# A change to a kernel

A Trainium2 kernel in raw Bass. Each change is traced through the code before it is run; then its result is given, and at the end why.

## The inputs

From the reference program:

~~~python
D_MODEL = 2048
BATCH = 1
SEQ = 256
DEPTH = 2
HEAD_DIM = 64
A_Q_HEADS = D_MODEL // (2 * HEAD_DIM)
A_KV_HEADS = 2
A_WINDOW = 128
B_HEADS = D_MODEL // (2 * HEAD_DIM)
C_HEADS = D_MODEL // HEAD_DIM
C_PAIRS = ((128, 1), (512, 4), (2048, 16))
BLOCK = 128
D_FF = ((8 * D_MODEL // 3 + 255) // 256) * 256
N_EVEN = (DEPTH + 1) // 2
N_ODD = DEPTH // 2
EVEN_IN = (A_Q_HEADS + 2 * A_KV_HEADS + 3 * B_HEADS) * HEAD_DIM
EVEN_OUT = (A_Q_HEADS + B_HEADS) * HEAD_DIM
ODD_IN = 3 * C_HEADS * HEAD_DIM
ODD_OUT = C_HEADS * HEAD_DIM
RMS_EPS = 1e-6
kernel_name = 'hybrid_swa_sink_stickbreak_dilated'
_drawn_inputs = setup_inputs
def setup_inputs(seed: int = 0) -> dict:
    key = jax.random.key(seed)
    ks = jax.random.split(key, 15)
    def normal(k, shape, scale):
        return jax.random.normal(k, shape, jnp.float32) * scale
    out_scale = (2.0 * DEPTH) ** -0.5
    return {
        'x': normal(ks[0], (BATCH, SEQ, D_MODEL), 1.0),
        'attn_norm': 1.0 + normal(ks[1], (DEPTH, D_MODEL), 0.1),
        'ffn_norm': 1.0 + normal(ks[2], (DEPTH, D_MODEL), 0.1),
        'even_w_in': normal(ks[3], (N_EVEN, D_MODEL, EVEN_IN), D_MODEL ** -0.5),
        'even_q_norm': 1.0 + normal(ks[4], (N_EVEN, HEAD_DIM), 0.1),
        'even_k_norm': 1.0 + normal(ks[5], (N_EVEN, HEAD_DIM), 0.1),
        'even_sinks': normal(ks[6], (N_EVEN, A_Q_HEADS), 0.5),
        'even_w_out': normal(ks[7], (N_EVEN, EVEN_OUT, D_MODEL), EVEN_OUT ** -0.5 * out_scale),
        'odd_w_in': normal(ks[8], (N_ODD, D_MODEL, ODD_IN), D_MODEL ** -0.5),
        'odd_q_norm': 1.0 + normal(ks[9], (N_ODD, HEAD_DIM), 0.1),
        'odd_k_norm': 1.0 + normal(ks[10], (N_ODD, HEAD_DIM), 0.1),
        'odd_w_out': normal(ks[11], (N_ODD, ODD_OUT, D_MODEL), ODD_OUT ** -0.5 * out_scale),
        'ffn_w_gate': normal(ks[12], (DEPTH, D_MODEL, D_FF), D_MODEL ** -0.5),
        'ffn_w_up': normal(ks[13], (DEPTH, D_MODEL, D_FF), D_MODEL ** -0.5),
        'ffn_w_down': normal(ks[14], (DEPTH, D_FF, D_MODEL), D_FF ** -0.5 * out_scale),
    }
def setup_inputs(seed=0):
    import zlib
    import numpy as np
    out = dict(_drawn_inputs(seed))
    spreads = {}
    factors = {'even_q_norm': 6.21,
     'even_k_norm': 5.646,
     'even_sinks': 23.683,
     'odd_q_norm': 4.162,
     'odd_k_norm': 4.096}
    for name, (base, spread) in spreads.items():
        noise = np.random.default_rng([zlib.crc32(name.encode()), seed]).standard_normal(out[name].shape)
        drawn = base * np.exp(spread * noise) if base else spread * noise
        out[name] = __import__('jax').numpy.asarray(drawn.astype(out[name].dtype))
    for name, factor in factors.items():
        out[name] = (out[name] * factor).astype(out[name].dtype)
    return out
~~~

## The kernel

This version passes the check below. Parts that the changes do not touch are left out, as marked.

~~~python
from contextlib import ExitStack, contextmanager
import numpy as np
import concourse.bass as bass
from concourse import mybir
F32 = mybir.dt.float32
F32R = mybir.dt.float32r
U16 = mybir.dt.uint16
ALU = mybir.AluOpType
ACT = mybir.ActivationFunctionType
AX_X = mybir.AxisListType.X
P = 128
HD = 64
GROUP = 8
NB = 512
CHUNK = 4 * NB
HALF = CHUNK // 2
RAW = 4
SPLIT = 4
AHEAD = 3
# ... lines 20 to 24 left out
PARTS = {"seven": ("two", "one", "sums_a", "sums_b"), "eight": ("pair", "pair"), "last": ("first", "second")}
SPOTS = tuple((k, i) for k, of in enumerate(BLOCK) for i in range(len(PARTS[of])))
STARTS = tuple(SPOTS.index((k, 0)) for k in range(len(BLOCK)))
RING = tuple(p for p, (k, _) in enumerate(SPOTS) if k not in ADDED)
FIRST_K = 5
FIRST_SPOT = STARTS[FIRST_K]
SEVENS = tuple(k for k, of in enumerate(BLOCK) if of == "seven")
# ... lines 32 to 51 left out
DOWN = tuple(tuple(tuple("seven" if q in at else "last" if (p, q) == (1, DOWN_PAIRS - 1) else "eight"
                         for q in range(DOWN_PAIRS)) for p, at in enumerate(passes)) for passes in DOWN_SEVENS)
# ... lines 54 to 61 left out
def splits_of_block():
    high, low, whole = {}, {}, len(SPOTS)
    for i, p in enumerate(RING):
# ... lines 65 to 79 left out
class Count:
# ... lines 81 to 84 left out
    def value(self, more=0, unit=1):
        at = (self.c + more) * unit
        return at if self.i is None else self.i * (self.per * unit) + at
    def slot(self, ring, more=0):
        assert self.per % ring == 0
        return (self.c + more) % ring
    def turn(self, ring, more=0, plus=0, unit=1):
        at = ((self.c + more) // ring + plus) * unit
        return at if self.i is None else self.i * (self.per // ring * unit) + at
class Counts:
    def __init__(self):
# ... lines 96 to 108 left out
        self.ring = Count()
# ... lines 110 to 123 left out
        self.kt = Count()
        self.sets = [Count(), Count()]
    @contextmanager
    def loop(self, eng, rounds, sets=(0, 0), **per):
        known = {"half": self.half, "chunk": self.chunk, "made": self.made, "raw": self.raw, "up": self.up,
                 "sums": self.sums, "mix": self.mix, "silu": self.silu, "direct": self.direct, "norm": self.norm, "qkT": self.qkT, "pair": self.pair,
                 "hT": self.hT, "kt": self.kt, "ring": self.ring, "negated": self.negated, "lows": self.lows}
# ... lines 131 to 140 left out
def steps_at(slots, k):
    at, pairs, lag = slots
    visit, later = [], []
    for i, t in enumerate(at):
# ... lines 145 to 160 left out
def steps_a(t):
# ... lines 162 to 166 left out
    for j, (at, merge) in enumerate(CHAINS_A):
        out += chain_steps(j, t, at, merge)
    return out
def steps_c(g, t, last):
# ... lines 171 to 179 left out
    for i, (chain, merge) in enumerate(zip((1, 5, second, second + 3), (6, 9, second + 5, second + 8))):
        out += chain_steps(at + i, t, chain, merge)
    return out
def make_constants(n_a, n_c):
# ... lines 184 to 191 left out
    parts = {
# ... lines 193 to 202 left out
    return np.concatenate([v.astype(np.float32) for v in parts.values()], 1), \
        {n: v.shape[1] for n, v in parts.items()}, bias.astype(np.float32)
def decoder_kernel(nc, widths, x_in, attn_norm, ffn_norm, even_w_in, even_q_norm, even_k_norm, even_sinks,
                   even_w_out, odd_w_in, odd_q_norm, odd_k_norm, odd_w_out, w_gate, w_up, w_down,
                   consts, bias_in, out):
    _, SEQ, D = x_in.shape
    FF = w_gate.shape[2]
    MT = SEQ // P
    KT = D // P
    JB = D // NB
# ... lines 213 to 221 left out
    for name, width in widths.items():
        OFF[name] = at
        at += width
# ... lines 225 to 232 left out
    with ExitStack() as ctx:
        def sb(name, shape, dt, stack=ctx):
            return stack.enter_context(nc.sbuf_tensor(name, shape, dt))
        def sem(name):
            return ctx.enter_context(nc.semaphore(name))
        sb("to_2k", [P, 480], F32)
        raw = sb("raw", [P, RAW, CHUNK], F32)
        w_hi = sb("w_hi", [P, SPLIT, HALF], F32R)
        w_lo = sb("w_lo", [P, SPLIT, HALF], F32R)
# ... lines 242 to 306 left out
        acc_all = ctx.enter_context(nc.psum_tensor("acc", [P, 4, NB], F32))
        acc = [acc_all[:, i, :] for i in range(4)]
        work_all = ctx.enter_context(nc.psum_tensor("work", [P, 4, NB], F32))
        work = [work_all[:, i, :] for i in range(4)]
        one_g, six, five = acc[0], acc[2], acc[3]
        four = acc[1]
# ... lines 313 to 327 left out
        hi_ready = sem("hi_ready")
        lo_ready = sem("lo_ready")
        half_used = sem("half_used")
# ... lines 331 to 385 left out
        def xT_banks(j, pair):
            return (work[0:2], work[2:4], acc[0:2], acc[2:4])[j % 2 if pair is None else pair]
# ... lines 388 to 408 left out
        def split_views(kind, s, r):
# ... lines 410 to 414 left out
            if kind in ("first", "second"):
                at = 1 - ("first", "second").index(kind)
# ... lines 417 to 421 left out
        def split_over(n, kind):
            n.made.c += 1
            raw_halves = {"plain": 1, "pair": 1, "first": 1, "second": 1, "one": 2}.get(kind, 0)
# ... lines 425 to 432 left out
        def walk(eng, e):
# ... lines 434 to 436 left out
            def half(hi="plain", lo="plain", **what):
                e.half(hi=hi, lo=lo, **what)
                if what.get("by_dma") is None:
                    n.spots.append(n.half.c)
                    n.ring.c += 1
                elif what["by_dma"]:
                    n.lows.c += 1
                n.half.c += 1
            def evacuate(dst, acc_set, pairs=0):
                e.evacuate(dst, acc_set, pairs)
                n.sets[acc_set].c += 1
            def xT(gain, j, needs=None, pair=None):
                e.xT(gain, j, needs, pair)
# ... lines 450 to 464 left out
            def qkT(src, dst, gain, gone=0):
                e.qkT(src, dst, gain, gone)
                n.qkT.c += 1
            def attend(slots, k, kind, kt0, layer_c=None, kv=None):
                steps = steps_a(k) if kind == "soft" else [step + (0,) for step in steps_at(slots, k)]
                for what, j, gone, scored in steps:
                    e.attend(what, j, gone, kind, kt0, layer_c, kv, scored)
                if k == slots[0][-1] + 1:
                    n.pair.c += sum(v is not None for v in slots[1])
            def nat_words(src, plain=False):
                e.nat_words(src, plain)
                n.turn.c += 1
            def attend_c(g, t):
                if g >= 0:
                    for what, j, gone, scored in steps_c(g, t, g == CG - 1):
                        e.attend(what, j, gone, "soft", 0, None, None, scored)
                    if t == 0:
                        e.nat_merge(kT, 1, n.turn.c, n.pair.c + 4 * g)
                    if t == 1:
                        evacuate(v_nat, g % 2, 4 * g)
                if g < CG - 1:
                    if t in (9, 18):
                        norm_a(q_nat if t == 9 else k_nat)
                    if t in (11, 20):
                        norm_b(q_nat if t == 11 else k_nat)
                    if t in (12, 21):
                        nat_words(q_nat if t == 12 else k_nat)
                    if t in (15, 17):
                        e.nat_merge(qT, t // 17, n.turn.c, n.pair.c + 4 * (g + 1))
                    if t == 20:
                        e.nat_scale(qk_gain[:, 2:3], n.turn.c)
                    if t == 23:
                        e.nat_merge(kT, 0, n.turn.c, n.pair.c + 4 * (g + 1))
            def needed(x0, k):
                return (first_lo, 1) if x0 + k == 0 else (xT_ready, x0 + k // 2 + 1)
            def block(acc_set, src=(xT_hi, xT_lo), extra=None, first=False, added=None, then=AHEAD * ("plain",)):
                x0 = n.xT.c // JB * JB if n.xT.c % JB else n.xT.c - JB
                for k in range(8):
# ... lines 503 to 509 stand in the diff
                e.residual(banks)
                n.x.c += 1
            def down_residual(j, behind=0):
                e.down_residual(j, behind)
                n.x.c += 1
            def mix(i, out=None, since=None):
                e.mix(i, out, i + 1 if since is None else since)
                if i == 5:
                    n.sets[1].c += 1
                if out and i >= 7:
                    n.x.c += 1
                if i == 7 and not out:
                    n.sets[1].c += 1
                    n.silu.c += 1
                if i == (8 if out else 7):
                    n.mix.c += 1
            def rms(step):
                if 0 <= step < JB:
                    e.squares(step, n.x.c - JB + step + 1)
                if step == JB:
                    e.rms()
                    n.rms.c += 1
            def stick(t):
                attend(VISITS_B, t, "stick", NA // 2)
                for i, (words, merges, scale, src, dst, scored) in enumerate(TURNS_B):
                    if t in merges:
                        (e.nat_merge if dst is qT else e.key_merge)(dst, merges.index(t), i + 2, scored)
                    if t == scale:
                        e.nat_scale(HD ** -0.5, i + 2)
                    if t == words:
                        nat_words(src, True)
            def x_words(j):
                e.x_words(j)
                n.x_turn.c += 1
            def x_take(gain, j, turn):
                e.x_take(gain, j, turn)
                n.xT.c += 1
            def out_projection(gain, kind):
                src = (oT_hi, oT_lo)
# ... lines 549 to 551 left out
                for j in range(JB):
                    for cc in range(last):
                        half(src=src, kts=(2 * cc, 2 * cc + 1), acc_set=j % 2, start=cc == 0, stop=cc == last - 1,
                             needs=(oT_ready, p0 + 2 * cc + 2))
# ... lines 556 to 562 left out
                    e.partial(acc[2 * (j % 2):2 * (j % 2) + 2], j)
# ... lines 564 to 566 left out
                x0, t0 = n.x.c, n.x_turn.c + 1
                for j in range(JB):
                    for cc in (last, last + 1):
                        half(src=src, kts=(2 * cc, 2 * cc + 1), acc_set=j % 2, start=cc == last,
                             stop=cc == last + 1, needs=(oT_ready, p0 + 2 * cc + 2), added=x0 + j - 1 if j >= 2 else None)
                        if (j, cc) == (2, last):
                            e.squares(0, x0 + 1)
# ... lines 574 to 577 left out
                    if j < 3:
                        residual(acc[2 * (j % 2):2 * (j % 2) + 2])
# ... lines 580 to 583 left out
            def feed_forward(layer):
                x0 = n.x.c + 1
                t0 = n.x_turn.c - XQ + 1
                def with_gate(k):
                    if k in (0, 2):
                        x_take(2 + layer, 1 + k // 2, t0 + 1 + k // 2)
                    if k == 0:
                        residual(acc[2:4])
                    if k == 1:
                        e.x_merge(2, t0 + 2)
                    if k == 3:
                        xT(2 + layer, 3, x0)
# ... lines 596 to 599 left out
                block(0, extra=with_gate, first=True, added=x0 - 1)
                e.gate(0, acc[0:2])
# ... lines 602 to 623 left out
                first = PARTS["seven"]
                block(1, extra=lambda k: with_up(k), added=x0, then=(first[0], first[1], None))
                e.up(1, acc[2:4])
# ... lines 627 to 633 left out
                def joint(spots, extra, joins=False, more=True):
                    for p in spots:
# ... lines 636 to 648 left out
                        if of == "seven":
                            half(hi=hi, lo=lo, part=i, f=SEVENS.index(k), layer=layer, first=k == SEVENS[0], last=last, closes=last)
                        else:
                            kt = 2 * k + i
                            half(hi=hi, lo=lo, kt=kt, start=kt == 0, held=joins and kt == 0,
                                 direct_stop=kt == 2 * SEVENS[-1] - 1, by_dma=i if k in ADDED else None)
# ... lines 655 to 664 left out
                        extra(p)
# ... lines 666 to 692 left out
                def jobs(h, base, raw):
                    for u, (p, q) in enumerate(units):
# ... lines 695 to 710 left out
                def down(p, events, base, raw):
# ... lines 712 to 714 left out
                    for q, what in enumerate(of):
                        for i in range(len(PARTS[what])):
# ... lines 717 to 720 left out
                            ahead = dict(hi=kinds[h + AHEAD], lo=kinds[h + AHEAD - 1], staged=n.taken.c % STAGED, begins=i == 0)
                            if what == "seven":
                                half(part=i, layer=layer, first=q == sevens[0], last=q == sevens[-1], closes=closes, **ahead)
                            elif what == "last":
                                half(columns=i, **ahead)
                            else:
                                half(kt=i, start=(q, i) == (0, 0), held=(q, i) == (0, 0),
# ... lines 728 to 743 left out
                        e.silu(h // 2 - 1)
                    part = h - starts[0][q]
                    if part < 2 and q in (HIDDEN_MERGE, HIDDEN_LAST):
                        take_hidden(FB - 2 + (HIDDEN_MERGE, HIDDEN_LAST).index(q), part)
                    if part < 2 and q == HIDDEN_WORDS:
                        take_words(part)
                def second_pass(q, h, after):
                    if h in SECOND_MIX:
                        mix(SECOND_MIX.index(h), (0, layer))
                    if layer == 0:
                        turn_early(h - FIRST_TURN)
                    if 0 <= after < 4:
                        for i in ((0,), (1,), (2, 3), (4, 5))[after]:
                            e.mix_last(i)
                        if after == 3:
                            n.mix.c += 1
                            n.sets[0].c += 1
                            n.sets[1].c += 1
                n.ups_ahead = True
                joint(range(FIRST_SPOT), words_of)
                with n.loop(eng, (FB - 3) // 2, half=2 * len(SPOTS), made=2 * len(RING), ring=2 * len(RING), raw=32, up=32,
                            sums=2 * len(SEVENS), mix=2, silu=2, direct=2, negated=4 * len(ADDED), lows=2 * len(ADDED),
                            sets=(0, 4), hT=2) as j:
                    body(2 * j)
                    body(2 * j + 1)
                body(FB - 3, LAST_MERGES)
                joint(range(FIRST_SPOT, len(SPOTS)), staged_first, more=False)
                n.ups_ahead = False
                base, raw = n.half.c, n.raw.c - (AHEAD - 1)
                down(0, first_pass, base, raw)
                down(1, second_pass, base, raw)
                if layer == 1:
                    down_residual(3)
            e.begin()
            e.first_tiles()
# ... lines 779 to 785 stand in the diff
                if k == 0:
                    e.second_turn()
                    n.xT.c += 1
                    n.on_pe.c += 1
# ... lines 790 to 796 stand in the diff
                     width=2 * P)
                if k == 2:
                    norm_a(q_nat)
            e.evacuate_kv(0)
            n.sets[0].c += 1
            def layer0(t):
                if t == 0:
                    norm_b(q_nat)
                if t == 1:
                    norm_a(k_dup)
                if t == 2:
                    norm_b(k_dup)
                if t == 3:
                    qkT(k_dup, kT, 1)
                    qkT(q_nat, qT, 0)
                attend(([v for v, _, _ in VISITS_A], range(NA // 2)), t, "soft", 0, 0, 0)
                if t == 9:
                    norm_a(q_nat)
                if t == 11:
                    norm_b(q_nat)
                if t == 12:
                    nat_words(q_nat)
                if t in (14, 15):
                    e.nat_merge(qT, t - 14, 1, PAIRS)
                if t == 18:
                    e.nat_scale(qk_gain[:, 0:1], 1)
                if t == 17:
                    evacuate(q_nat, 0)
                stick(t)
                if t == 38:
                    evacuate(v_nat, 0, NA // 2)
            block(1, extra=layer0)
            evacuate(q_nat, 1)
            block(0, extra=lambda k: layer0(8 + k))
            block(1, extra=lambda k: layer0(16 + k))
            evacuate(k_nat, 1)
            block(0, extra=lambda k: layer0(24 + k))
            block(1, extra=lambda k: layer0(32 + k))
            evacuate(q_nat, 1)
            block(0, extra=lambda k: layer0(40 + k))
            evacuate(k_nat, 0)
            block(1, extra=lambda k: layer0(48 + k))
            out_projection(2, "stick")
            feed_forward(0)
            x0 = n.x.c
            def with_queries(k):
                if k == 0:
                    down_residual(3, 1)
                if k == 1:
                    xT(1, 2, x0, pair=0)
                if k == 3:
                    xT(1, 3, x0 + 1, pair=1)
                rms(k - 2)
            block(0, extra=with_queries, first=True)
            evacuate(q_nat, 0)
            block(1, extra=lambda k: attend_c(-1, 8 + k))
            evacuate(k_nat, 1)
            block(0, extra=lambda k: attend_c(-1, 16 + k))
            for g in range(CG - 1):
                b = (g + 1) % 2
                block(b, extra=lambda k: attend_c(g, k))
                evacuate(q_nat, b)
                block(1 - b, extra=lambda k: attend_c(g, 8 + k))
                evacuate(k_nat, 1 - b)
                block(b, extra=lambda k: attend_c(g, 16 + k))
# ... lines 862 to 865 left out
        class Steps:
            def __init__(self, begin=nothing, first_tiles=nothing, second_high=nothing, second_turn=nothing, keep_busy=nothing, first_split=nothing, half=nothing, evacuate=nothing,
# ... lines 868 to 876 left out
                self.n, self.begin, self.keep_busy, self.first_split = None, begin, keep_busy, first_split
# ... lines 878 to 890 left out
        block = ctx.enter_context(nc.Block())
        @block.sync
        def _(sp):
            n = Counts()
            def chunk(src, tiles=None):
                if n.chunk.past(RAW):
                    sp.wait_ge(lo_ready, n.ring.value(2 * (1 - RAW)))
                s = n.chunk.slot(RAW)
                dst = raw[:, s, :]
                if tiles:
                    dst = dst.rearrange("p (t n) -> p t n", t=tiles)
                sp.dma_start(dst, src).then_inc(raw_loaded[s], 16)
                n.chunk.c += 1
                n.half.c += 2
                n.ring.c += 2
            def pair_chunk(layer, k, cols, kind, freed, of=(w_gate, w_up), added=None, by_dma=False):
                if added is not None:
                    for low in low_added:
                        sp.wait_ge(low, n.lows.value(-added, unit=16))
                    sp.nop(nofuse=True)
                sp.wait_ge(lo_ready, n.ring.value(-freed))
                assert not by_dma or n.chunk.slot(RAW) == (FIRST_SLOT + k) % RAW
                s, u = n.chunk.slot(RAW), n.up.slot(RAW)
                dst = raw[:, s, :].rearrange("p (t w n) -> p w t n", t=2, w=2)
                rows = slice(2 * k * P, (2 * k + 2) * P)
                for w, loaded in ((1, raw_loaded[s]), (0, up_loaded[u])):
                    sp.dma_start(dst[:, w, :, :],
                                 of[1 - w][layer][rows, cols[1 - w]].rearrange("(t p) n -> p t n", p=P)).then_inc(loaded, 16)
# ... lines 919 to 921 left out
                n.ring.c += 0 if by_dma else len(PARTS[kind])
                n.lows.c += int(by_dma)
            def columns(w, cols, which=range(KT // 4), after=None):
# ... lines 925 to 974 left out
            def out_projection(w, turns={}):
                for which in (range(3), [3]):
                    for j in range(JB):
                        first = 3 * j if len(which) == 3 else 12 + j
                        columns(w, slice(j * NB, (j + 1) * NB), which,
                                after(turns, [(k, first + i) for i, k in enumerate(which)]))
            def feed_forward(layer):
                columns(w_gate[layer], slice(0, NB), after={1: lambda: turn_x(0), 2: lambda: turn_x(1), 3: lambda: turn_x(2)})
                columns(w_up[layer], slice(0, NB))
                def joint_pair(before, k, cols):
                    added = sum(by_dma for _, by_dma in before[1 - RAW:]) if before[-RAW][1] else None
                    pair_chunk(layer, k, cols, BLOCK[k], sum(r for r, _ in before[-RAW:]) - 2, added=added, by_dma=k in ADDED)
                    before.append((0 if k in ADDED else len(PARTS[BLOCK[k]]), k in ADDED))
                before = RAW * [(2, False)]
                for k in range(FIRST_K):
                    joint_pair(before, k, 2 * (slice(NB, 2 * NB),))
# ... lines 991 to 996 left out
                with n.loop(sp, (FB - 3) // 2, chunk=16, up=16, ring=2 * len(RING), lows=2 * len(ADDED), half=2 * len(SPOTS), hT=2) as j:
# ... lines 998 to 1000 left out
                for k in range(FIRST_K, len(BLOCK)):
                    joint_pair(before, k, 2 * (slice((FB - 1) * NB, FB * NB),))
                rest = [(q, of, [slice((2 * p + w) * NB, (2 * p + w + 1) * NB) for w in range(2)])
                        for p in range(2) for q, of in enumerate(DOWN[layer][p])]
                for i, (q, of, cols) in enumerate(rest):
# ... lines 1006 to 1011 left out
            first = even_w_in[0].rearrange("(c t p) n -> c p t n", t=2, p=P)
            def half_load(h, loaded):
                sp.dma_start(raw[:, h // 2, (h % 2) * HALF:(h % 2 + 1) * HALF].rearrange("p (t n) -> p t n", t=2),
                             first[h][:, :, 0:NB]).then_inc(loaded, 16)
# ... lines 1016 to 1022 left out
            n.ring.c += 4
            for k in range(2, KT // 4):
                load_x(sp, k)
                columns(even_w_in[0], slice(0, NB), [k])
# ... lines 1027 to 1033 left out
            for i, first in enumerate([NB] + [BQ + t * AQ + g * NB for g in range(2) for t in range(3)]):
                columns(even_w_in[0], slice(first, first + NB), after=after({**{t: turn_weights for t in TURN_A}, **{t: turn_nat for t in (10, 14, 21, 25)}},
# ... lines 1036 to 1039 left out
            def late_bias():
                sp.wait_ge(half_used, ffn_halves)
                for s in LATE_BIAS:
                    load_bias(s)
            for g in range(CG):
# ... lines 1045 to 1051 left out
                for t in range(3):
                    columns(odd_w_in[0], slice(g * NB + t * D, (g + 1) * NB + t * D),
# ... lines 1054 to 1063 left out
        @block.gpsimd
        def _(pool):
            def begin():
# ... lines 1067 to 1070 left out
                for col, g in enumerate((even_q_norm, even_k_norm, odd_q_norm, odd_k_norm)):
# ... lines 1072 to 1083 left out
            def nat_words(src, plain):
# ... lines 1085 to 1095 left out
                pairs = src[:, :, :].rearrange("p m n -> p (m n)").bitcast(U16).rearrange("p (n w) -> p n w", w=2)
# ... lines 1097 to 1108 left out
        @block.scalar
        def _(act):
            def split(kind="plain"):
# ... lines 1112 to 1117 left out
                elif kind in ("plain", "pair", "two", "first"):
# ... lines 1119 to 1123 left out
                if n.made.past(SPLIT):
                    act.wait_ge(half_used, n.half.value(n.spots[n.made.c - SPLIT - n.ring.c] - n.half.c + 1))
                out, src = split_views(kind, s, r)
                act.activation(w_hi[:, s, 0:out], src, ACT.Copy).then_inc(hi_ready, 1)
# ... lines 1128 to 1136 left out
            def evacuate(dst, acc_set, pairs):
                n = e.n
                act.wait_ge(half_used, n.half.value())
# ... lines 1140 to 1148 left out
                for m in range(MT):
                    last = act.activation(dst[:, m, :], acc[2 * acc_set + m][:, :], ACT.Copy, scale=rstd[:, m:m + 1])
                last.then_inc(acc_free[acc_set], 1)
# ... lines 1152 to 1171 left out
            def x_take(gain, j, turn):
                b = (turn - 1) % 2
                act.wait_ge(x_merged, 2 * turn)
                for t in range(4):
                    kt = 4 * j + t
                    last = act.activation(xT_hi[:, kt, :], (qT, kT)[b][:, t, :], ACT.Copy,
                                          scale=gains[:, gain * KT + kt:gain * KT + kt + 1])
# ... lines 1179 to 1183 left out
            def evacuate_kv(acc_set):
                act.wait_ge(half_used, e.n.half.value())
                act.wait_ge(rstd_ready, 1)
                for m in range(MT):
                    for g in range(2):
                        for r in range(2):
                            act.activation(k_dup[:, m, (2 * g + r) * HD:(2 * g + r + 1) * HD],
                                           acc[2 * acc_set + m][:, g * HD:(g + 1) * HD], ACT.Copy,
                                           scale=rstd[:, m:m + 1])
                    last = act.activation(v_nat[:, m, 0:AK], acc[2 * acc_set + m][:, AK:2 * AK], ACT.Copy,
                                          scale=rstd[:, m:m + 1])
                last.then_inc(acc_free[acc_set], 1)
            def first_tiles():
                act.wait_ge(xT_done, 1)
                for kt in range(2):
                    last = act.activation(xT_hi[:, kt, :], xT_banks(0, None)[0][:, kt * SEQ:(kt + 1) * SEQ],
                                          ACT.Copy, scale=gains[:, kt:kt + 1])
                last.then_inc(xhi_ready, 1)
            def xT_high(gain, j, needs, pair):
                act.wait_ge(xT_done, e.n.on_pe.value(1))
                for t in range(0 if e.n.xT.c else 2, 4):
                    kt = 4 * j + t
                    last = act.activation(xT_hi[:, kt, :],
                                          xT_banks(j, pair)[t // 2][:, (t % 2) * SEQ:(t % 2 + 1) * SEQ],
                                          ACT.Copy, scale=gains[:, gain * KT + kt:gain * KT + kt + 1])
# ... lines 1209 to 1223 left out
            def qkT(src, dst, gain, gone):
# ... lines 1225 to 1228 left out
                if src is k_dup:
                    banks = banks[0:1]
                scale = qk_gain[:, gain:gain + 1]
                for b, bank in enumerate(banks):
# ... lines 1233 to 1235 left out
            def attend(what, j, gone, kind, kt0, slope, kv, scored=None):
# ... lines 1237 to 1264 left out
                if what == "score":
# ... lines 1266 to 1268 left out
                    for b in range(2):
                        for m, (lo, hi) in enumerate(((0, P), (P, S384))):
# ... lines 1271 to 1285 left out
            def gate(acc_set, banks):
                n = e.n
                act.wait_ge(half_used, n.half.value())
# ... lines 1289 to 1293 left out
                last.then_inc(acc_free[acc_set], 1)
            def x_forms(k):
                if k == 4:
                    act.wait_ge(form_made, 3 * e.n.ffn.value())
                    for f, of in enumerate(forms):
# ... lines 1299 to 1314 left out
            def direct_out(i, more, ahead=1):
                n = e.n
                if i == 0:
                    act.wait_ge(words_ready, n.hT.value(more, unit=2))
                    act.wait_ge(acc_free[1], n.sets[1].value())
                    act.wait_ge(half_used, n.half.value(-1))
                    act.activation(silu_g[:, 0, :], work[0][:, :], ACT.Copy).then_inc(direct_free, 1)
                    act.activation(hid[:, 0, :], work[2][:, :], ACT.Copy)
                if i == 1:
                    act.wait_ge(half_used, n.half.value(ahead))
# ... lines 1325 to 1327 left out
            def negate(k, step, more):
# ... lines 1329 to 1331 left out
                if step == 0:
                    act.wait_ge(raw_loaded[r // 2], n.raw.turn(2 * RAW, more, plus=1, unit=16))
                    act.wait_ge(up_loaded[n.up.slot(2 * RAW, more if n.ups_ahead else 0) // 2], n.up.turn(2 * RAW, more if n.ups_ahead else 0, plus=1, unit=16))
                    act.wait_ge(half_used, n.half.value(-1))
                src = raw[:, r // 2, i * HALF:(i + 1) * HALF]
                if step < 2:
                    act.activation(added_lo[i][:, :], src, ACT.Copy, scale=-1.0).then_inc(negated, 1)
                else:
                    act.activation(added_hi[:, i, :], src, ACT.Copy).then_inc(rounded, 1)
                if step == 3:
                    past_pair(n)
            def mix(i, out, since):
                n = e.n
                if i == 0:
                    act.wait_ge(acc_free[1], n.sets[1].value())
                    act.wait_ge(half_used, n.half.value(-since))
# ... lines 1348 to 1351 left out
            def mix_last(i):
                n = e.n
                if i == 0:
                    act.wait_ge(mix_two, n.mix.value())
                    act.wait_ge(half_used, n.half.value(-1))
# ... lines 1357 to 1361 left out
            def stage_high(k, used, layer):
# ... lines 1363 to 1365 left out
                act.wait_ge(half_used, used)
# ... lines 1367 to 1373 left out
        @block.vector
        def _(dve):
            def split(kind="plain"):
# ... lines 1377 to 1380 left out
                dve.wait_ge(hi_ready, n.made.value(1))
                out, src = split_views(kind, s, r)
                dve.tensor_tensor(w_lo[:, s, 0:out], src, w_hi[:, s, 0:out].bitcast(F32), ALU.subtract).then_inc(lo_ready, 1)
                split_over(n, kind)
            def make_sums(step, since, more):
# ... lines 1386 to 1388 left out
                if step == 0:
                    dve.wait_ge(lo_ready, n.made.value(-since))
# ... lines 1391 to 1399 left out
            def x_forms(k):
                n = e.n
                done = n.ffn.value()
                if k == 0:
                    dve.wait_ge(xT_ready, n.xT.value())
                    for f, of in enumerate(SEVENS):
# ... lines 1406 to 1423 left out
                if k == 5:
                    dve.wait_ge(fhi_ready, done)
                    for f, of in enumerate(forms):
                        last = dve.tensor_tensor(form_lo[:, f, :, :], of, form_hi[:, f, :, :].bitcast(F32), ALU.subtract)
                    last.then_inc(flo_ready, 1)
            def mix(i, out, since):
                n = e.n
                made, t = n.mix.value(unit=2), n.mix.value(unit=MT)
                if i == 1:
                    dve.wait_ge(half_used, n.half.value(-since))
# ... lines 1434 to 1464 left out
            def mix_last(i):
                n = e.n
                made = n.mix.value(unit=2)
                first, second = (x[:, :, j * NB:(j + 1) * NB] for j in (2, 3))
                if i == 1:
                    dve.wait_ge(half_used, n.half.value(-2))
# ... lines 1471 to 1473 left out
                    dve.tensor_tensor(first[:, 0, :], one_g, first[:, 0, :], ALU.add).then_inc(mixed, 1)
# ... lines 1475 to 1477 left out
                if i == 3:
                    dve.wait_ge(mix_made, made + 2)
                    dve.tensor_tensor(first[:, 1, :], shared[:, 1, :], first[:, 1, :], ALU.add).then_inc(mixed, 1)
                if i == 4:
                    dve.tensor_tensor(second, acc_all[:, 1:2, :].broadcast_to([P, MT, NB]), second, ALU.add).then_inc(acc_free[0], 1)
                if i == 5:
                    dve.wait_ge(acc_free[0], n.sets[0].value(1))
                    for m, (done, by) in enumerate(((acc_free[1], 1), (mix_two, 1))):
# ... lines 1486 to 1491 left out
            def evacuate_kv(acc_set):
# ... lines 1493 to 1496 left out
            def nat_words(src, plain):
# ... lines 1498 to 1503 left out
                pairs = src[:, :, :].rearrange("p m n -> p (m n)").bitcast(U16).rearrange("p (n w) -> p n w", w=2)
# ... lines 1505 to 1507 left out
            def first_tiles():
                dve.wait_ge(xhi_ready, 1)
                for kt in range(2):
                    last = dve.scalar_tensor_tensor(
                        out=xT_lo[:, kt, :], in0=xT_banks(0, None)[0][:, kt * SEQ:(kt + 1) * SEQ],
                        scalar=gains[:, kt:kt + 1], in1=xT_hi[:, kt, :].bitcast(F32), op0=ALU.mult, op1=ALU.subtract)
# ... lines 1514 to 1544 left out
            def x_take(gain, j, turn):
                b = (turn - 1) % 2
                for t in range(4):
                    kt = 4 * j + t
                    if t % 2 == 0:
                        dve.wait_ge(xhi_ready, e.n.xT.value(unit=2) + t // 2 + 1)
                    last = dve.scalar_tensor_tensor(
                        out=xT_lo[:, kt, :], in0=(qT, kT)[b][:, t, :],
                        scalar=gains[:, gain * KT + kt:gain * KT + kt + 1], in1=xT_hi[:, kt, :].bitcast(F32),
                        op0=ALU.mult, op1=ALU.subtract)
                last.then_inc(xT_ready, 1)
            def xT_low(gain, j, needs, pair):
                for t in range(0 if e.n.xT.c else 2, 4):
                    kt = 4 * j + t
                    if t % 2 == 0:
                        dve.wait_ge(xhi_ready, e.n.xT.value(unit=2) + t // 2 + 1)
                    last = dve.scalar_tensor_tensor(
                        out=xT_lo[:, kt, :], in0=xT_banks(j, pair)[t // 2][:, (t % 2) * SEQ:(t % 2 + 1) * SEQ],
                        scalar=gains[:, gain * KT + kt:gain * KT + kt + 1], in1=xT_hi[:, kt, :].bitcast(F32),
# ... lines 1564 to 1590 left out
            def attend(what, j, gone, kind, kt0, slope, kv, scored=None):
# ... lines 1592 to 1607 left out
                if what == "score":
# ... lines 1609 to 1614 left out
                    for b in range(2):
                        for m, (lo, hi) in enumerate(((0, P), (P, S384))):
# ... lines 1617 to 1629 left out
                if (what, kind) == ("scale", "soft"):
# ... lines 1631 to 1636 left out
                    for b in range(2):
                        for m, (lo, hi) in enumerate(((0, P), (P, S384))):
# ... lines 1639 to 1641 left out
                if what == "words":
# ... lines 1643 to 1646 left out
                    parts = p_buf[:, :, :].rearrange("p h k -> p (h k)").bitcast(U16).rearrange("p (n w) -> p n w", w=2)
                    for w in range(2):
                        last = dve.tensor_copy(p_words[:, at, w, :, :].rearrange("p h k -> p (h k)"), parts[:, :, w])
# ... lines 1650 to 1663 left out
            def partial(banks, j):
                n = e.n
                dve.wait_ge(half_used, n.half.value())
# ... lines 1667 to 1671 left out
            def residual(banks):
                n = e.n
                j = n.x.c % JB
                dve.wait_ge(half_used, n.half.value())
# ... lines 1676 to 1681 left out
            def down_residual(j, behind):
# ... lines 1683 to 1686 left out
                for m in range(MT):
                    if m == 0:
                        dve.wait_ge(sums_done, n.ffn.value(unit=2) + j - 3)
                    else:
                        dve.wait_ge(half_used, n.half.value(-behind))
# ... lines 1692 to 1697 left out
            def up(acc_set, banks):
                n = e.n
                dve.wait_ge(half_used, n.half.value())
# ... lines 1701 to 1707 left out
                last.then_inc(acc_free[acc_set], 1)
# ... lines 1709 to 1714 left out
            def make_forms(step, p, q, layer):
# ... lines 1716 to 1718 left out
                (a0, a1), (b0, b1) = ([hT[:, kt, m * P:(m + 1) * P] for m in range(MT)] for kt in (2 * q, 2 * q + 1))
# ... lines 1720 to 1747 left out
        @block.tensor
        def _(pe):
            scored_soft = Count()
            def keep_busy(times):
                for _ in range(times):
                    pe.matmul(acc[0][:, 0:P], q_nat[:, 0, 0:P], q_nat[:, 0, P:2 * P], start=True, stop=True)
            def begin():
                pe.wait_ge(zeros_made, 1)
                keep_busy(11)
# ... lines 1757 to 1759 left out
            def three(out_ps, x_hi, x_lo, wh, wl, start, stop):
                pe.matmul(out_ps, x_hi, wh, start=start, stop=False)
                pe.matmul(out_ps, x_hi, wl, start=False, stop=False)
                return pe.matmul(out_ps, x_lo, wh, start=False, stop=stop)
            def seven_part(part, f, layer, first, last, closes, staged, begins):
                n = e.n
                s = n.ring.slot(SPLIT)
                if staged is None:
                    his, los = ([t[:, 2 * SEVENS[f] + i, :] for i in range(2)] for t in (xT_hi, xT_lo))
                else:
                    f = n.unit.c % len(SEVENS)
                    his, los = ([t[:, 2 * staged + i, :] for i in range(2)] for t in (stage_hi, stage_lo))
                xs = [[(hi[:, m * P:(m + 1) * P], lo[:, m * P:(m + 1) * P]) for hi, lo in zip(his, los)] for m in range(MT)]
                fs = [(form_hi[:, f, i, :], form_lo[:, f, i, :]) for i in range(4)]
                wh, wl = ([w[:, s, i * NB:(i + 1) * NB] for i in range(2)] for w in (w_hi, w_lo))
                pe.wait_ge(lo_ready, n.ring.value(1))
                if part == 0:
                    if staged is None:
# ... lines 1778 to 1781 left out
                    three(work[2], *fs[0], wh[0], wl[0], False, closes)
                    done = three(work[0], *xs[0][1], wh[1], wl[1], False, closes)
                if part == 1:
                    if first:
                        pe.wait_ge(acc_free[1], n.sets[1].value())
                    if first and staged is not None:
                        pe.wait_ge(xT_ready, n.xT.value())
                    done = three(one_g, *xs[0][0], wh[0], wl[0], first, last)
                if part == 2:
                    three(work[1], *xs[1][1], wh[0], wl[0], False, closes)
                    done = three(six, *fs[3], wh[1], wl[1], first, last)
                if part == 3:
                    three(four, *fs[1], wh[0], wl[0], first, last)
                    done = three(five, *fs[2], wh[1], wl[1], first, last)
                done.then_inc(half_used, 1)
            def added_half(i, kt, start, held):
# ... lines 1798 to 1801 left out
                for w in (1, 0):
                    wh, wl = (t[:, w * NB:(w + 1) * NB] for t in (added_hi[:, i, :], added_lo[i][:, :]))
                    for m in range(MT):
                        if held and (w, m) != (0, 0):
                            pe.wait_ge(direct_free, n.direct.value(unit=4) - {(1, 0): 3, (1, 1): 1, (0, 1): 0}[w, m])
                        rows = slice(m * P, (m + 1) * P)
                        last = three(work[2 - 2 * w + m], xT_hi[:, kt, rows], xT_lo[:, kt, rows], wh, wl, start, False)
                last.then_inc(half_used, 1)
            def eight_half(kt, start, direct_stop, held, staged, begins):
                n = e.n
                s = n.ring.slot(SPLIT)
                x_hi, x_lo = (xT_hi[:, kt, :], xT_lo[:, kt, :]) if staged is None else (stage_hi[:, 2 * staged + kt, :], stage_lo[:, 2 * staged + kt, :])
                pe.wait_ge(lo_ready, n.ring.value(1))
                if staged is not None and begins:
                    pe.wait_ge(slo_ready, n.taken.value(1))
                for w in (1, 0):
                    wh, wl = (t[:, s, w * NB:(w + 1) * NB] for t in (w_hi, w_lo))
                    for m in range(MT):
                        if held and (w, m) != (0, 0):
                            pe.wait_ge(direct_free, n.direct.value(unit=4) - {(1, 0): 3, (1, 1): 1, (0, 1): 0}[w, m])
                        rows = slice(m * P, (m + 1) * P)
                        last = three(work[2 - 2 * w + m], x_hi[:, rows], x_lo[:, rows], wh, wl, start,
                                     direct_stop and (w, m) == (0, 1))
                last.then_inc(half_used, 1)
            def last_half(columns, staged, begins):
                n = e.n
                s = n.ring.slot(SPLIT)
                pe.wait_ge(lo_ready, n.ring.value(1))
                if begins:
                    pe.wait_ge(slo_ready, n.taken.value(1))
                for m in range(MT):
                    rows = slice(m * P, (m + 1) * P)
                    for t in range(2):
                        wh, wl = (w[:, s, t * NB:(t + 1) * NB] for w in (w_hi, w_lo))
                        last = three(work[2 * columns + m], stage_hi[:, 2 * staged + t, rows], stage_lo[:, 2 * staged + t, rows],
                                     wh, wl, False, t == 1)
                    last.then_inc(half_used if m else sums_done, 1)
# ... lines 1839 to 1845 stand in the diff
                s = n.ring.slot(SPLIT)
                if part is not None:
                    return seven_part(part, f, layer, first, last, closes, staged, begins)
                if kt is not None:
# ... lines 1850 to 1855 stand in the diff
                if start and added is not None:
                    pe.wait_ge(x_ready, added)
                if needs is not None:
                    pe.wait_ge(*needs)
                for a, kt in enumerate(kts):
                    wh, wl = (w[:, s, a * width:(a + 1) * width] for w in (w_hi, w_lo))
                    for m in range(MT):
                        rows = slice(m * P, (m + 1) * P)
                        last = three(acc[2 * acc_set + m][:, 0:width], src[0][:, kt, rows], src[1][:, kt, rows],
                                     wh, wl, start and a == 0, stop and a == len(kts) - 1)
                last.then_inc(half_used, 1)
            def four_by_two(src, banks, tiles=4):
                for t in range(tiles):
                    for m in range(MT):
                        at = (t % 2) * SEQ + m * P
                        last = pe.transpose(banks[t // 2][:, at:at + P], src(m, t), ident[:, :])
                return last
            def xT(gain, j, needs, pair):
                n = e.n
                if needs is None:
                    pe.wait_ge(x_loaded[j], 16)
                else:
                    pe.wait_ge(x_ready, needs)
                if n.xT.c >= 2:
                    pe.wait_ge(xT_ready, n.xT.c - 1)
                if n.xT.c == 1:
                    pe.wait_ge(gains_ready, 1)
                four_by_two(lambda m, t: x[:, m, (4 * j + t) * P:(4 * j + t + 1) * P],
                            xT_banks(j, pair)).then_inc(xT_done, 1)
            def qkT(src, dst, gain, gone):
                n = e.n
                pe.wait_ge(normed, n.norm.value())
                if dst is kT and n.pair.past(1):
                    pe.wait_ge(oT_ready, n.pair.value())
                if dst is qT and scored_soft.c:
# ... lines 1891 to 1893 left out
                four_by_two(lambda m, t: src[:, m, t * P:(t + 1) * P], banks,
                            2 if src is k_dup else 4).then_inc(qkT_done, 1)
            def attend(what, j, gone, kind, kt0, slope, kv, scored=None):
                n = e.n
                pair = n.pair.value(j + 1)
                rows = [slice(b * HD, (b + 1) * HD) for b in range(2)]
                two = kind == "soft"
                if what == "pv":
# ... lines 1902 to 1914 left out
                    for k, m, first, stop in ((0, 1, True, False), (0, 0, True, True), (1, 1, False, True)):
                        for b in range(2):
                            h = 2 * (j % 4) + b if kv is None else j // 4
                            last = pe.matmul(o[rows[b], m, :], v_nat[:, k, h * HD:(h + 1) * HD],
                                             pt[:, b, (k + m) * P:(k + m + 1) * P], start=first, stop=stop)
# ... lines 1920 to 1943 left out
                if (what, kind) == ("qk", "soft"):
# ... lines 1945 to 1951 left out
                    for m, (lo, hi) in ((1, (P, S384)), (0, (0, P))):
                        for b in range(2):
                            last = pe.matmul(banks[:, b, lo:hi], qT[rows[b], j % 4, m * P:(m + 1) * P],
                                             kT[rows[b], key, 0:hi - lo], start=True, stop=True)
                    last.then_inc(s_done, 1)
                if (what, kind) == ("qk", "stick"):
                    banks = score_banks(j)
                    for b in range(2):
                        pe.matmul(banks[:, b, 0:SEQ], kT[rows[b], j % PAIRS, 0:P], qT[rows[b], j % PAIRS, :], start=True, stop=False,
                                  skip_group_check=True)
                    for b in range(2):
                        last = pe.matmul(banks[:, b, SEQ:S384], kT[rows[b], j % PAIRS, P:SEQ], qT[rows[b], j % PAIRS, P:SEQ],
                                         start=False, stop=False, skip_group_check=True)
                    last.then_inc(s_done, 1)
            e = Steps(begin=begin, keep_busy=keep_busy, second_turn=lambda: xT(0, 1, None, None), half=half, xT=xT, qkT=qkT, attend=attend,
                      turn=lambda j, needs: xT(1, j, needs, 2 + j))
# ... lines 1968 to 1986 left out
~~~

## The check

Each version is built for the chip and then run in the instruction-level simulator with its race detector on. The run must end, and the outputs must be finite and agree with the reference within bounds. A version can fail by a data race, a semaphore race, a deadlock, NaN or inf, wrong values, a read of memory that it has not written, or a refusal by the build. The simulator fills memory that was never written with NaN and refuses most reads of bytes that still belong to an earlier tile.

## Change 1, to the kernel above

~~~diff
--- before.py
+++ after.py
@@ -503,7 +503,7 @@
                     half(hi=then[k + AHEAD - 8] if k + AHEAD >= 8 else "plain",
                          lo=then[k + AHEAD - 9] if k + AHEAD - 1 >= 8 else "plain",
                          src=src, kts=(2 * k, 2 * k + 1), acc_set=acc_set, start=k == 0, stop=k == 7,
-                         needs=needed(x0, k) if first else None, added=added)
+                         needs=needed(x0, k) if first else None, added=added, parts=first == "opening" and k < 2)
                     if extra:
                         extra(k)
             def residual(banks):
@@ -779,7 +779,7 @@
             e.first_split(0)
             xT(0, 0)
             e.first_split(1)
-            e.keep_busy(14)
+            e.keep_busy(9)
             e.first_split(2)
             e.second_high()
             def with_a_queries(k):
@@ -790,7 +790,7 @@
                 if k in (2, 4):
                     xT(0, 1 + k // 2)
                 rms(k - 3)
-            block(1, extra=with_a_queries, first=True)
+            block(1, extra=with_a_queries, first="opening")
             evacuate(q_nat, 1)
             for k in range(4):
                 half(src=(xT_hi, xT_lo), kts=range(4 * k, 4 * k + 4), acc_set=0, start=k == 0, stop=k == 3,
@@ -1839,7 +1839,7 @@
             def half(src=None, kts=None, acc_set=None, start=False, stop=False, width=NB, needs=None,
                      added=None, hi=None, lo=None, kt=None, direct_stop=False,
                      part=None, f=None, layer=None, held=False, first=False, last=False, closes=False,
-                     staged=None, begins=False, columns=None, by_dma=None):
+                     staged=None, begins=False, columns=None, by_dma=None, parts=False):
                 n = e.n
                 if by_dma is not None:
                     return added_half(by_dma, kt, start, held)
@@ -1850,6 +1850,20 @@
                     return eight_half(kt, start, direct_stop, held, staged, begins)
                 if columns is not None:
                     return last_half(columns, staged, begins)
+                if parts:
+                    pe.wait_ge(hi_ready, n.ring.value(1))
+                    pe.wait_ge(*needs)
+                    tiles = [(a, kt, m, slice(m * P, (m + 1) * P)) for a, kt in enumerate(kts) for m in range(MT)]
+                    for a, kt, m, rows in tiles:
+                        wh = w_hi[:, s, a * width:(a + 1) * width]
+                        pe.matmul(acc[2 * acc_set + m][:, 0:width], src[0][:, kt, rows], wh, start=start and a == 0, stop=False)
+                        pe.matmul(acc[2 * acc_set + m][:, 0:width], src[1][:, kt, rows], wh, start=False, stop=False)
+                    pe.wait_ge(lo_ready, n.ring.value(1))
+                    for a, kt, m, rows in tiles:
+                        last = pe.matmul(acc[2 * acc_set + m][:, 0:width], src[0][:, kt, rows],
+                                         w_lo[:, s, a * width:(a + 1) * width], start=False, stop=False)
+                    last.then_inc(half_used, 1)
+                    return
                 pe.wait_ge(lo_ready, n.ring.value(1))
                 if start and n.sets[acc_set].past(1):
                     pe.wait_ge(acc_free[acc_set], n.sets[acc_set].value())
~~~

### Trace

1. The diff, hunk by hunk.
 - `block`: every `half` call in it gains `parts=first == "opening" and k < 2`.
 - Opening: `keep_busy(14)` becomes `keep_busy(9)`. This touches bank `acc[0]` and reads of `q_nat`.
 - First block: `first=True` becomes `first="opening"`.
 - PE `half` signature: gains `parts=False`.
 - PE `half` body: a new branch waits on `hi_ready`, then `needs`, issues eight matmuls on `w_hi`, waits on `lo_ready`, issues four on `w_lo`, increments `half_used`, and returns. It touches `acc[2]`, `acc[3]`, `w_hi`, `w_lo`, `xT_hi` and `xT_lo`.

2. Does the string "opening" alter anything else? In `block`, `first` is used in `needed(x0, k) if first else None` and in the new comparison. A nonempty string is truthy, so `needs` is as before. Other blocks pass `first=True` or `False`; neither equals "opening", so `parts` is False there. Only k=0 and k=1 of the opening block take the branch.

3. Does the keyword reach callees that cannot take it? `walk` calls `e.half(hi=hi, lo=lo, **what)` on each engine that runs it. PE's `half` names `parts`. The other engines' adapters are in left-out lines; they already receive `src`, `kts`, `needs`, `columns`, `staged`, `begins` and more. Nothing printed shows a closed list.

4. `keep_busy(9)`: five fewer `pe.matmul(acc[0][:, 0:P], q_nat..., start=True, stop=True)`. The loop has no wait and no increment, so no threshold moves. `acc[0]` is next opened by the kv halves with `start=k == 0`, and no printed reader uses the filler result. `evacuate(q_nat, 1)` waits `half_used >= n.half.value()`; the increment for a later half follows the filler on PE, and the Trainium skill's TensorE page states that MATMULs start and complete in program order. Writing `q_nat` therefore stays ordered after the filler's reads.

5. Names and slots in the new branch. `s = n.ring.slot(SPLIT)` stands above the branch, before the `part` test. `walk` increments `n.ring.c` after `e.half`, so at k=0 the slot is 0 and the threshold `n.ring.value(1)` is 1; at k=1, slot 1 and threshold 2. `n.ring.i` is None outside a loop, so these are plain numbers. `width` is NB=512, so `a*width:(a+1)*width` covers 0:512 and 512:1024 of HALF=1024. Each matmul is 128 by 512 fp32, one PSUM bank.

6. Does `hi_ready >= 1` mean that slot 0 of `w_hi` is complete? ACT's split ends in `act.activation(w_hi[:, s, 0:out], ...).then_inc(hi_ready, 1)`, one increment per made half. DVE guards its own read of that slot with `dve.wait_ge(hi_ready, n.made.value(1))`, the same numbering. `RING` excludes only `ADDED` spots in the feed-forward; at the opening ring and made indices agree. The bodies of `first_split` are left out. The steady state fixes the sum: DVE at made=3 waits for 4, so three opening halves account for three increments if that wait is to mean what it says. ACT is the printed incrementer, in one strict FIFO queue, so threshold 1 names half 0 and threshold 2 half 1.

7. `needs`: `xT(0, 0)` leaves `n.xT.c` at 1, JB is 2048/512=4, so `x0 = 1 // 4 * 4 = 0`. At k=0 `needed` gives `(first_lo, 1)`, and at k=1 `(xT_ready, 1)`. Both are tuples, so `pe.wait_ge(*needs)` unpacks. Before `first_lo`, DVE's `first_tiles` waits `xhi_ready >= 1`, after ACT wrote `xT_hi` tiles 0 and 1, then writes `xT_lo` tiles 0 and 1. At k=1, tiles 2 and 3 are the second half of the same turn, whose low part DVE writes after `xhi_ready`. Since `needs` precedes every read of `src[0]` and `src[1]`, taking the hi part early exposes no x operand.

8. Is `w_lo` read too soon? `pe.wait_ge(lo_ready, n.ring.value(1))` stands between the eight hi matmuls and the four low ones. PE's queue may pull weight loads ahead, but here `w_hi` and `w_lo` are moving operands; the stationary x tiles were covered by `needs` already. The wait gates the MATMULs that stream `w_lo`. That closes it.

9. Waits skipped by the early return. The omitted `if start and n.sets[acc_set].past(1): pe.wait_ge(acc_free...)` concerns a second use of the set; `n.sets[1].c` is 0 here, as no evacuation has happened. The `added` wait is void because `added` is None. The remaining candidates for bank conflict are the transposes: `xT_banks(j, None)` picks `work[0:2]` or `work[2:4]` by j%2, and filler is in `acc[0]`. Nothing else is seen in `acc[2]` or `acc[3]`.

10. Accumulation by hand at k=0, acc_set=1. Tiles in order: (a0,m0), (a0,m1), (a1,m0), (a1,m1). The first hi matmul into `acc[2]` has start=True, and so does the first into `acc[3]`; these are different banks, so neither clears the other's written-bits. Every later matmul has start=False and adds. At the end each bank holds x_hi·w_hi + x_lo·w_hi + x_hi·w_lo for both kts: six products per bank, the same set `three` makes. At k=1 `start` is False throughout. At k=2..7 the old path continues, and k=7 carries stop=True. The constant `stop=False` matches `stop=k == 7` for k<2. Only the fp32 summation order changes.

11. Release of slots. One `half_used` increment sits on the last low matmul, which completes after all hi ones by program order. ACT's reuse of slot 0 at made=4 waits for that half in `half_used`, and DVE's overwrite follows `hi_ready` for made=4. SP's waits on `lo_ready` are unchanged.

12. Can the new wait hang? The printed DVE split itself waits on `hi_ready`, so the added PE wait asks for what the low part already needs. ACT's first three splits precede any slot reuse (`n.made.past(SPLIT)` with SPLIT=4), so they do not depend on `half_used`. At k=0 the `second_turn` transposes still follow the half on PE, as before, and half 0 does not need them. No cycle forms.

13. Weighing: the riskiest new access is PE's read of `w_hi[:, 0, :]` before the low split is done. It is closed by `pe.wait_ge(hi_ready, n.ring.value(1))` against ACT's `then_inc(hi_ready, 1)`. The residual doubt is the unprinted `first_split` and engine adapters. The forecast is a pass.

Verdict before the run: it passes the check (chance of passing: 90 in 100).

### Result

The version passed the check. It also gave the right result on a Trainium2 chip.

## Why change 1 passed

A near version failed with a data race:

~~~text
PsumBankConflict: PSUM bank conflict (core 0): PE WRITE(acc) and the earlier DVE READ(acc) both use PSUM bank 1, partitions 0-31, and nothing orders them: the earlier instruction is DVE instruction #1114 and engine PE is only synchronized with DVE instructions through #1113.
Prior Instruction I-7317 : DVE TensorTensor out=[dt.float32@x_set+1536:[[4096, 128], [2048, 2], [1, 512]]] in=[dt.float32@acc_set+512:[[2048, 128], [0, 2], [1, 512]], dt.float32@x_set+1536:[[4096, 128], [2048, 2], [1, 512]]] op=AluOpType.add  update:S[acc_free0]++1
[cut]
~~~

From that version to this one:

~~~diff
--- before.py
+++ after.py
@@ -504,5 +504,5 @@
                          lo=then[k + AHEAD - 9] if k + AHEAD - 1 >= 8 else "plain",
                          src=src, kts=(2 * k, 2 * k + 1), acc_set=acc_set, start=k == 0, stop=k == 7,
-                         needs=needed(x0, k) if first else None, added=added, parts=first and k < 2)
+                         needs=needed(x0, k) if first else None, added=added, parts=first == "opening" and k < 2)
                     if extra:
                         extra(k)
@@ -791,5 +791,5 @@
                     xT(0, 1 + k // 2)
                 rms(k - 3)
-            block(1, extra=with_a_queries, first=True)
+            block(1, extra=with_a_queries, first="opening")
             evacuate(q_nat, 1)
             for k in range(4):
~~~

The new branch returns above `pe.wait_ge(acc_free[acc_set], n.sets[acc_set].value())` and above `pe.wait_ge(x_ready, added)`, so any block that takes it opens its banks without them. It is safe only where neither wait is needed. `parts=first == "opening" and k < 2`, with the single call `block(1, extra=with_a_queries, first="opening")`, confines it to the first use of set 1. There `n.sets[1].c` is 0, `added` is None and nothing in the printed code has read `acc[2]` or `acc[3]`.

The near version wrote `parts=first and k < 2`, so every block with `first=True` took the branch. Its message names a DVE read of `acc_set+512`, broadcast over two rows, added at `x_set+1536`, with an update of `acc_free0`. That matches `dve.tensor_tensor(second, acc_all[:, 1:2, :].broadcast_to([P, MT, NB]), second, ALU.add).then_inc(acc_free[0], 1)` in `mix_last`. The PE instruction is cut from the message. It is likely the start of `block(0, extra=with_queries, first=True)`, which writes `acc[0]` and `acc[1]` after the layer 0 feed-forward.

PE was synchronized through DVE #1113, one short of #1114. The deciding rule, from the message and the Trainium skill's PSUM page, is that two engines on one bank and quadrant need an order; here the `acc_free[0]` wait supplies it.

The trace in hindsight. The forecast was right. Step 9 decided it, listing the waits that the early return skips and showing both void for the opening block; step 2 showed that no other block takes the branch. Step 6 and step 12 rested on the left-out body of `first_split` for who raises `hi_ready` in the opening, and step 3 on the left-out engine adapters. The pass settles those doubts for the simulator, and the run on a Trainium2 chip also gave the right result. Step 13 named the `w_hi` read as riskiest; the near version's failure was at the skipped `acc_free` wait that step 9 covered.

To carry over. When a new early-return branch bypasses waits for freed PSUM banks, list every caller that can reach it and check for each whether an earlier reader of those banks exists.
